# Attention value product: the split-probability matmuls reordered and their wait divided into two

A Trainium2 kernel in raw Bass, reviewed for correctness before it was run.

## The reference

~~~python
import jax, jax.numpy as jnp
from jax import lax
import numpy as np
D_MODEL = 1024
BATCH = 1
SEQ = 1024
DEPTH = 2
N_A_LAYERS = DEPTH // 2
N_B_LAYERS = DEPTH - N_A_LAYERS
CHUNK = 128
SGU_WIDTH = D_MODEL
SGU_GROUPS = 8
SGU_GROUP_DIM = SGU_WIDTH // SGU_GROUPS
HEAD_DIM = 64
N_Q_HEADS = D_MODEL // HEAD_DIM
N_KV_HEADS = 4
Q_PER_KV = N_Q_HEADS // N_KV_HEADS
WINDOW = 128
BLOCK = WINDOW
D_FF = ((8 * D_MODEL // 3 + 255) // 256) * 256
CONV_WIDTH = 3
EPS = 1e-6
kernel_name = "yoco_gmlp_swa_sink_convffn"
def rms_norm(x, g):
    xf = x.astype(jnp.float32)
    y = xf * lax.rsqrt(jnp.mean(xf * xf, axis=-1, keepdims=True) + EPS)
    return (y * g.astype(jnp.float32)).astype(x.dtype)
def alibi_slopes(n_heads):
    h = jnp.arange(1, n_heads + 1, dtype=jnp.float32)
    return jnp.exp2(-8.0 * h / n_heads)
def causal_depthwise_conv(h, w, b):
    c = h.shape[-1]
    y = lax.conv_general_dilated(
        h, w[:, None, :].astype(h.dtype), window_strides=(1,),
        padding=[(CONV_WIDTH - 1, 0)], dimension_numbers=("NWC", "WIO", "NWC"),
        feature_group_count=c)
    return y + b.astype(h.dtype)
def conv_ffn(x, g_norm, w_in, conv_w, conv_b, w_out):
    h = rms_norm(x, g_norm)
    hu = causal_depthwise_conv(h @ w_in, conv_w, conv_b)
    gate, up = jnp.split(hu, 2, axis=-1)
    return (jax.nn.silu(gate) * up) @ w_out
def chunked_sgu(x, g_norm, w_in, g_v, w_s, b_s, w_out):
    b, s, _ = x.shape
    nc = s // CHUNK
    h = rms_norm(x, g_norm)
    z = jax.nn.gelu(h @ w_in, approximate=False)
    u, v = jnp.split(z, 2, axis=-1)
    v = rms_norm(v, g_v).reshape(b, nc, CHUNK, SGU_GROUPS, SGU_GROUP_DIM)
    tril = jnp.tril(jnp.ones((CHUNK, CHUNK), dtype=bool))
    w_causal = jnp.where(tril[None], w_s, 0).astype(v.dtype)
    sv = jnp.einsum("gts,bnsgc->bntgc", w_causal, v) + b_s.T.astype(v.dtype)[None, None, :, :, None]
    y = u.reshape(b, nc, CHUNK, SGU_GROUPS, SGU_GROUP_DIM) * sv
    return y.reshape(b, s, SGU_WIDTH) @ w_out
def to_band(t):
    b, s, hk, hd = t.shape
    blk = t.reshape(b, s // BLOCK, BLOCK, hk, hd)
    prev = jnp.pad(blk[:, :-1], ((0, 0), (1, 0), (0, 0), (0, 0), (0, 0)))
    return jnp.concatenate([prev, blk], axis=2)
def shared_kv(x, g_kv, w_kv, g_k):
    b, s, _ = x.shape
    kv = rms_norm(x, g_kv) @ w_kv
    k, v = jnp.split(kv, 2, axis=-1)
    k = rms_norm(k.reshape(b, s, N_KV_HEADS, HEAD_DIM), g_k)
    v = v.reshape(b, s, N_KV_HEADS, HEAD_DIM)
    return to_band(k), to_band(v)
def swa_sink_attention(x, k_band, v_band, g_norm, w_q, g_q, sinks, w_o):
    b, s, _ = x.shape
    nb = s // BLOCK
    q = (rms_norm(x, g_norm) @ w_q).reshape(b, s, N_Q_HEADS, HEAD_DIM)
    q = rms_norm(q, g_q).reshape(b, nb, BLOCK, N_KV_HEADS, Q_PER_KV, HEAD_DIM)
    logits = jnp.einsum("bntkgd,bnskd->bnkgts", q, k_band).astype(jnp.float32)
    logits = logits * (HEAD_DIM ** -0.5)
    t_idx = jnp.arange(BLOCK)[:, None]
    j_idx = jnp.arange(2 * BLOCK)[None, :]
    dist = t_idx + BLOCK - j_idx
    in_window = (dist >= 0) & (dist < WINDOW)
    first_blk = (jnp.arange(nb) == 0)[:, None, None] & (j_idx < BLOCK)[None]
    mask = in_window[None] & ~first_blk
    slopes = alibi_slopes(N_Q_HEADS).reshape(N_KV_HEADS, Q_PER_KV)
    bias = -slopes[:, :, None, None] * dist.astype(jnp.float32)[None, None]
    logits = jnp.where(mask[None, :, None, None], logits + bias[None, None], -jnp.inf)
    sink = sinks.astype(jnp.float32).reshape(N_KV_HEADS, Q_PER_KV)[None, None, :, :, None, None]
    m = jnp.maximum(jnp.max(logits, axis=-1, keepdims=True), sink)
    p = jnp.exp(logits - m)
    denom = jnp.sum(p, axis=-1, keepdims=True) + jnp.exp(sink - m)
    p = (p / denom).astype(v_band.dtype)
    o = jnp.einsum("bnkgts,bnskd->bntkgd", p, v_band).reshape(b, s, N_Q_HEADS * HEAD_DIM)
    return o @ w_o
def setup_inputs(seed: int = 0) -> dict:
    key = jax.random.key(seed)
    ks = jax.random.split(key, 20)
    def nrm(k, shape, scale):
        return jax.random.normal(k, shape, jnp.float32) * scale
    def gain(k, shape):
        return 1.0 + 0.1 * jax.random.normal(k, shape, jnp.float32)
    qd = N_Q_HEADS * HEAD_DIM
    return {
        "x": nrm(ks[0], (BATCH, SEQ, D_MODEL), 1.0),
        "a_norm": gain(ks[1], (N_A_LAYERS, D_MODEL)),
        "a_w_in": nrm(ks[2], (N_A_LAYERS, D_MODEL, 2 * SGU_WIDTH), D_MODEL ** -0.5),
        "a_v_norm": gain(ks[3], (N_A_LAYERS, SGU_WIDTH)),
        "a_w_s": nrm(ks[4], (N_A_LAYERS, SGU_GROUPS, CHUNK, CHUNK), CHUNK ** -0.5),
        "a_b_s": gain(ks[5], (N_A_LAYERS, SGU_GROUPS, CHUNK)),
        "a_w_out": nrm(ks[6], (N_A_LAYERS, SGU_WIDTH, D_MODEL), SGU_WIDTH ** -0.5),
        "f_norm": gain(ks[7], (DEPTH, D_MODEL)),
        "f_w_in": nrm(ks[8], (DEPTH, D_MODEL, 2 * D_FF), D_MODEL ** -0.5),
        "f_conv_w": nrm(ks[9], (DEPTH, CONV_WIDTH, 2 * D_FF), CONV_WIDTH ** -0.5),
        "f_conv_b": nrm(ks[10], (DEPTH, 2 * D_FF), 0.02),
        "f_w_out": nrm(ks[11], (DEPTH, D_FF, D_MODEL), D_FF ** -0.5),
        "kv_norm": gain(ks[12], (D_MODEL,)),
        "w_kv": nrm(ks[13], (D_MODEL, 2 * N_KV_HEADS * HEAD_DIM), D_MODEL ** -0.5),
        "k_norm": gain(ks[14], (HEAD_DIM,)),
        "b_norm": gain(ks[15], (N_B_LAYERS, D_MODEL)),
        "b_w_q": nrm(ks[16], (N_B_LAYERS, D_MODEL, qd), D_MODEL ** -0.5),
        "b_q_norm": gain(ks[17], (N_B_LAYERS, HEAD_DIM)),
        "b_sinks": nrm(ks[18], (N_B_LAYERS, N_Q_HEADS), 1.0),
        "b_w_o": nrm(ks[19], (N_B_LAYERS, qd, D_MODEL), qd ** -0.5),
    }
def reference(x, a_norm, a_w_in, a_v_norm, a_w_s, a_b_s, a_w_out,
              f_norm, f_w_in, f_conv_w, f_conv_b, f_w_out,
              kv_norm, w_kv, k_norm,
              b_norm, b_w_q, b_q_norm, b_sinks, b_w_o):
    k_band = None
    v_band = None
    for layer in range(DEPTH):
        if layer < N_A_LAYERS:
            i = layer
            x = x + chunked_sgu(x, a_norm[i], a_w_in[i], a_v_norm[i], a_w_s[i], a_b_s[i], a_w_out[i])
        else:
            j = layer - N_A_LAYERS
            x = x + swa_sink_attention(x, k_band, v_band, b_norm[j], b_w_q[j], b_q_norm[j],
                                       b_sinks[j], b_w_o[j])
        x = x + conv_ffn(x, f_norm[layer], f_w_in[layer], f_conv_w[layer], f_conv_b[layer],
                         f_w_out[layer])
        if layer == N_A_LAYERS - 1:
            k_band, v_band = shared_kv(x, kv_norm, w_kv, k_norm)
    return x
_drawn_inputs = setup_inputs
def setup_inputs(seed=0):
    import zlib
    import numpy as np
    out = dict(_drawn_inputs(seed))
    spreads = {}
    factors = {'f_conv_b': 3.245, 'k_norm': 3.597, 'b_norm': 3.514, 'b_q_norm': 3.514, 'b_sinks': 8.0}
    for name, (base, spread) in spreads.items():
        noise = np.random.default_rng([zlib.crc32(name.encode()), seed]).standard_normal(out[name].shape)
        drawn = base * np.exp(spread * noise) if base else spread * noise
        out[name] = __import__('jax').numpy.asarray(drawn.astype(out[name].dtype))
    for name, factor in factors.items():
        out[name] = (out[name] * factor).astype(out[name].dtype)
    return out
~~~

## The kernel before

This version passed the check below.

Parts that the change does not touch are left out, as marked.

~~~python
from contextlib import ExitStack
import concourse.bass as bass
from concourse import mybir
P = 128
D = 1024
T = 1024
KT = D // P
NCH = T // P
HALF = T // 2
HD = 64
NKV = 4
QPK = 4
FF = 2816
FT = FF // P
PAIRS = FT // 2
HB = 1024
RING = 2
EPS = 1e-6
MASKED = 1e30
ALU = mybir.AluOpType
ACT = mybir.ActivationFunctionType
F32 = mybir.dt.float32
F32R = mybir.dt.float32r
AX_X = mybir.AxisListType.X
COL_A_NORM = 0
COL_F_NORM = COL_A_NORM + KT
COL_KV_NORM = COL_F_NORM + 2 * KT
COL_B_NORM = COL_KV_NORM + KT
COL_A_V = COL_B_NORM + KT
COL_QG = COL_A_V + KT
COL_KG = COL_QG + 1
COL_SINK = COL_KG + 1
COL_CONV = COL_SINK + 16
N_PARAM = COL_CONV + 2 * 4 * 2 * FT
R_BANK = ((6, 7), (2, 5), (6, 7), (2, 5))
SPREAD_AT = {0: 0, 1: 2, 3: 4}
LOADS_BEFORE_KV = 4 * KT // 2
ADDED = (0, 14, 30, 44)
OUTS_A = 2 * KT
COLS_A = D // 512
COLS_ALL = (D + 2 * NKV * HD + D) // 512
TILES_A = KT // 2
BANKS_A = OUTS_A // 2
BANKS_B = BANKS_A + NKV * KT
ARENA = 212800
SUB = 4 * P
FIRST = ((0, 0, 1), (0, 1, 2), (0, 2, 4), (1, 0, 2), (1, 2, 4))
FIRST_AT = {0: 1, 1: 2, 4: 3}
RING_F = 7
LEAD = 5
QUADS = 2 * PAIRS
STEPS = 7 * PAIRS
PLAIN_W = 8
PLAIN_P = 16
FW_IN = PLAIN_W + 7 * (QUADS - 2)
FW = FW_IN + STEPS
PROD_IN = PLAIN_P + 7 * (QUADS - 2)
PROD_F = PROD_IN + STEPS
COPIES = 8 + 2 * (QUADS - 2)
ADDS = 5 * (QUADS - 2)
LOADS_F = QUADS // 2
B11, B21, T1, T4, B22, T2, T3, B12 = range(8)
SUMS = ("S1", "S2", "S3", "S4")
RAW = {"A11": 0, "A12": 1, "A22": 3}
PRODUCTS = {"P1": ("A11", B11, 0, True), "P6": ("S2", T2, 1, True), "P2": ("A12", B21, 0, False),
            "P7": ("S3", T3, 1, False), "P5": ("S1", T1, 2, True), "P4": ("A22", T4, 1, False),
            "P3": ("S4", B22, 2, False)}
ORDER = ("P1", "P6", "P2", "P7", "P5", "P4", "P3")
STEADY = [(q, p) for q in range(2) for p in ORDER]
PLAIN_BANK = (((0, 1), (6, 7)), ((3, 4), (2, 1)))
PLAIN_AT = {(0, 0, 0): 1, (0, 1, 0): 2, (1, 0, 0): 3, (1, 1, 0): 4, (0, 0, 1): 5, (0, 1, 1): 6, (1, 0, 1): 7, (1, 1, 1): 8}
TOKENS_BESIDE = ((), (), (0,), (1,), (2,), (3,), (4, 5), (6, 7))
TAIL = 6 * PAIRS
BANKS_U, BANKS_V = (0, 1, 6, 7), (2, 3, 4, 5)
A12, A11, A21, A22 = range(4)
DIRECT = 10
LG_FIRST = 6
V_SLOTS = ((0, 1), (2, 3), (4, 5), (6,), (7,))
OUT_STEPS = ("P2", "P1", "P5", "P6", "P4", "P7", "P3")
OUT_DIRECT = {0: (0, A12), 1: (PAIRS, A11), 4: (2 * PAIRS, A22)}
OUT_SUMMED = {2: 32, 3: 48, 6: 64}
OUT_TARGETS = (((0, 0, 1),), ((0, 0, 1),), ((1, 0, -1), (1, 4, 1)), ((1, 0, 1),), ((0, 4, 1),),
               ((0, 4, -1), (1, 4, -1)), ((1, 0, 1),))
OUT_ADDS = [(s, d, half, first + d, sign) for s in range(7) for d in range(4) for half, first, sign in OUT_TARGETS[s]]
TOKEN_GROUPS = ((0, 4), (4, 8), (8, PAIRS))
PRIOR = (9, 10, 13, 11, 12, 15, 16)
# ... lines 87 to 105 left out
class Count:
    def __init__(self, start=0):
        self.start, self.n, self.i, self.stride, self.first = start, 0, None, 0, 0
    def add(self, k=1):
        self.n += k
        return self.now()
    def now(self, off=0):
        v = self.start + self.n + off
        return v if self.i is None else self.i * self.stride + v
    def some(self):
# ... lines 116 to 123 left out
def build(nc, x_t, w_av, w_au, w_ao, w_f_in, w_f_out, w_kv, w_q, w_o, w_s, b_s, params, c_dram, x_dram, out_t):
    ctx = ExitStack()
    with ctx:
        def sem(name):
            return ctx.enter_context(nc.semaphore(name))
        start = (nc.sbuf_base + 31) // 32 * 32
        plan = [0]
        ctx.enter_context(nc.sbuf_tensor("arena", [P, ARENA // 4], F32))
# ... lines 132 to 212 left out
        slopes = sb("slopes", [P, NKV * QPK], F32)
        vd_hi = sb("vd_hi", [P, NCH, 2, HD], F32R, at)
        vd_lo = sb("vd_lo", [P, NCH, 2, HD], F32R)
        pT_hi = sb("pT_hi", [P, 2, 2, QPK * P], F32R)
        pT_lo = sb("pT_lo", [P, 2, 2, QPK * P], F32R)
        o_hi, o_lo = [], []
        for half in range(2):
# ... lines 220 to 229 left out
        banks = ctx.enter_context(nc.psum_tensor("banks", [P, 8, HALF], F32))
# ... lines 231 to 328 left out
        pT_full = sem("pT_full")
        pT_hi_done = sem("pT_hi_done")
        pT_ready = sem("pT_ready")
        o_full = sem("o_full")
        o_hi_done = sem("o_hi_done")
# ... lines 334 to 554 left out
        def _(pool):
# ... lines 556 to 651 left out
            blk, vds = Count(), Count()
            def q_lower(j, n, off):
                pool.wait_ge(q2_hi_done, blk.now(off))
                nc.gpsimd.tensor_tensor(q2[:, :, 1, :],
                                        q_sb[:, bass.ds(j, 1), n, :].rearrange("p a (h d) -> p (a h) d", d=HD),
                                        q2[:, :, 0, :].bitcast(F32), ALU.subtract).then_inc(q2_ready, 1)
            def v_lower(j, part):
                t = slice(4 * part, 4 * part + 4)
                pool.wait_ge(vd_hi_done, vds.add())
                nc.gpsimd.tensor_tensor(vd_lo[:, t, :, :], twice(vv_sb[:, t, bass.ds(j * HD, HD)]),
                                        vd_hi[:, t, :, :].bitcast(F32), ALU.subtract).then_inc(vd_ready, 1)
            def split(slot):
                pool.wait_ge(w_hi_done[slot], use[slot].add())
# ... lines 665 to 700 left out
        def _(act):
# ... lines 702 to 884 left out
            def ffn(layer, norm):
# ... lines 886 to 888 left out
                conv = COL_CONV + layer * 8 * FT
                def upper(i, n, second=False):
                    q, p = STEADY[n % 14]
                    source = PRODUCTS[p][0]
# ... lines 893 to 905 left out
                def copy(i, q, r, product):
                    act.wait_ge(prod_full, product)
                    act.wait_ge(taps_done, i * 4 + (k0 + 2 * q - 2 - r))
                    nc.scalar.activation(z_part(q, r, 0), banks[:, 3 * q, :], ACT.Copy).then_inc(z_copied, 1)
                def tap(i, q, r, plain=False):
                    if plain:
                        act.wait_ge(z_copied, COPIES * layer + PLAIN_AT[q, r, 1])
# ... lines 913 to 924 left out
                def silu(i, r):
                    act.wait_ge(taps_done, i * 4 + (k0 + 2 - r))
                    nc.scalar.activation(y_row(0, r), y_row(0, r), ACT.Silu).then_inc(silu_done, 1)
                def body(i, more=True, second=False):
                    for q in range(2):
                        n = 7 * q
# ... lines 931 to 1050 left out
                with act.Fori(2, PAIRS - 1) as i:
                    body(i)
                body(PAIRS - 1, False)
                out_phase()
            ffn(0, 1)
# ... lines 1056 to 1091 left out
            o_outs = Count(BANKS_A)
            def q_copy(off, bank=6):
                act.wait_ge(qT_full, blk.now(off))
                nc.scalar.activation(qT[:, :, :].rearrange("p h t -> p (h t)"), flat(bank, 1),
                                     ACT.Copy).then_inc(qT_done, 1)
            def p_upper(m, off=0):
                st = slice(1 if m == 0 else 0, 2)
                act.wait_ge(pT_full, blk.now(off - 1))
                nc.scalar.activation(pT_hi[:, m % 2, st, :], banks[:, 2 + st.start:4, :],
                                     ACT.Copy).then_inc(pT_hi_done, 1)
            def o_upper(m, off=0):
                act.wait_ge(o_full, blk.now(off - 2))
                o_ps = banks[:, 7, :].rearrange("p (m e t) -> p m e t", m=2, e=2)
                for e in range(2):
                    last = nc.scalar.activation(o_hi[m // 4][e * HD:(e + 1) * HD, :, m % 4 * P:(m % 4 + 1) * P],
                                                o_ps[e * HD:(e + 1) * HD, :, e, :], ACT.Copy)
                last.then_inc(o_hi_done, 1)
            def v_upper(j, part):
                t = slice(4 * part, 4 * part + 4)
                nc.scalar.activation(vd_hi[:, t, :, :], twice(vv_sb[:, t, bass.ds(j * HD, HD)]),
                                     ACT.Copy).then_inc(vd_hi_done, 1)
            def keys_upper(bank=0):
# ... lines 1114 to 1224 left out
        def _(dve):
# ... lines 1226 to 1452 left out
            def ffn(layer, norm, beside, ending):
# ... lines 1454 to 1477 left out
                def c21(i, q, end):
                    dve.wait_ge(prod_full, end)
                    nc.vector.tensor_tensor(z_part(q, 1, 0), banks[:, 3 * q + 1, :], z_part(q, 1, 0),
                                            ALU.subtract).then_inc(z_added, 1)
                def c12(i, q, end, part=None):
                    dve.wait_ge(prod_full, end)
                    nc.vector.tensor_tensor(z_part(q, 0, 1), banks[:, 3 * q + 2, :],
                                            z_part(q, 0, 1) if part is None else part,
                                            ALU.subtract).then_inc(z_added, 1)
                def tap_1(i, q, r):
# ... lines 1488 to 1503 left out
                def second_quads():
# ... lines 1505 to 1540 left out
                    for n in (16, 17, 18):
                        lower(1, n)
                def body(i, more=True, early=False):
                    for q in range(2):
                        n = 7 * q
# ... lines 1546 to 1689 left out
                loop(3, PAIRS - 4, [(steps, 4)], body)
                body(PAIRS - 1, False)
                out_phase()
                ending()
# ... lines 1694 to 1754 left out
            sums, sink_exp = small[:, 7, 0:4], small[:, 7, 4:8]
            def p_lower(m, off=0):
                st = slice(1 if m == 0 else 0, 2)
                dve.wait_ge(pT_hi_done, blk.now(off - 1))
                nc.vector.tensor_tensor(pT_lo[:, m % 2, st, :], banks[:, 2 + st.start:4, :],
                                        pT_hi[:, m % 2, st, :].bitcast(F32), ALU.subtract).then_inc(pT_ready, 1)
            def o_lower(m, off=0):
                dve.wait_ge(o_hi_done, blk.now(off - 2))
                o_ps = banks[:, 7, :].rearrange("p (m e t) -> p m e t", m=2, e=2)
                for e in range(2):
                    part = slice(e * HD, (e + 1) * HD)
                    t = slice(m % 4 * P, (m % 4 + 1) * P)
                    last = nc.vector.tensor_tensor(o_lo[m // 4][part, :, t], o_ps[part, :, e, :],
                                                   o_hi[m // 4][part, :, t].bitcast(F32), ALU.subtract)
                last.then_inc(o_ready, 1)
            def add_step_outs(n, which=(0, 1)):
# ... lines 1771 to 1871 left out
            ffn(1, 3, nothing, nothing)
        @block.tensor
        def _(pe):
            use = [Count() for _ in range(RING)]
# ... lines 1876 to 1882 left out
            def mean(norm, half, added):
                pe.wait_ge(sq_added, added)
                for t in range(4):
                    mm = nc.tensor.matmul(banks[:, R_BANK[norm][half], t:t + 1], acc[:, half, t * P:(t + 1) * P],
                                          ones[:, 0:1], start=True, stop=True)
                mm.then_inc(ms_full, 1)
            def spread(norm, half):
                pe.wait_ge(diag_done, SPREAD_AT[norm] + half + 1)
                nc.tensor.matmul(banks[:, R_BANK[norm][half], :], ones[:, :], acc[:, half, :], start=True,
                                 stop=True).then_inc(r_full, 1)
            def h_wait(norm, half, k):
                pe.wait_ge(h_ready[k % 2], 8 * norm_at(norm) + 4 * half + k // 2 + 1)
            def three(out, w_h, w_l, m_h, m_l, start, stop, **kw):
                nc.tensor.matmul(out, w_h, m_h, start=start, stop=False, **kw)
                nc.tensor.matmul(out, w_h, m_l, start=False, stop=False, **kw)
                return nc.tensor.matmul(out, w_l, m_h, start=False, stop=stop, **kw)
            cols = [Count(1), Count(1)]
            def h_tile(h, k, n):
                if isinstance(h, list):
                    return h[n // 4][:, k, n % 4 * P:(n % 4 + 1) * P]
                return h[:, k, n * P:(n + 1) * P]
            def columns(s, h_hi, h_lo, norm=None, beside={}, pieces=False):
                pe.wait_ge(cols_free[s], cols[s].now())
                def piece(n, k):
                    bank, c0, kh, k4 = 4 * s + n // 2, n % 2 * 256, k // 4, k % 4
                    return three(banks[:, bank, c0:c0 + 256], h_tile(h_hi, k, n), h_tile(h_lo, k, n),
                                 w_hi[:, kh, k4 * 256:(k4 + 1) * 256], w_lo[:, kh, k4 * 256:(k4 + 1) * 256],
                                 k == 0 and n % 2 == 0, k == KT - 1, skip_group_check=True)
# ... lines 1911 to 1944 left out
            def rows_half(slot, s, half, h_hi, h_lo, signal=None):
                tok = slice(half * HALF, (half + 1) * HALF)
                for k in range(KT):
                    mm = three(banks[:, 2 * s + half, :], w_hi[:, slot, k * P:(k + 1) * P],
                               w_lo[:, slot, k * P:(k + 1) * P], h_hi[:, k, tok], h_lo[:, k, tok],
                               k == 0, k == KT - 1)
# ... lines 1951 to 1963 left out
            def out_bank(b, pieces):
                if outs[b].some():
                    pe.wait_ge(out_free[b], outs[b].now())
                for n, (w_h, w_l, m_h, m_l) in enumerate(pieces):
                    mm = three(banks[:, 4 + b, :], w_h, w_l, m_h, m_l, n == 0, n == len(pieces) - 1)
                mm.then_inc(out_full[b], 1)
                outs[b].add()
# ... lines 1971 to 1984 left out
            def mix(g):
                pe.wait_ge(vn_ready, g_n.now(1))
                if g_n.some():
                    pe.wait_ge(mix_free, g_n.now())
                w = wst[:, bass.ds(g, 1), :, :].rearrange("p g a t -> p (g a t)")
                for n in range(NCH):
                    to = banks[:, 4 + n // 2, n % 2 * 256:(n % 2 + 1) * 256]
                    nc.tensor.matmul(to, vn_hi[:, n, :], w, start=True, stop=False)
                    mm = nc.tensor.matmul(to, vn_lo[:, n, :], w, start=False, stop=True)
                mm.then_inc(mix_full, 1)
                g_n.add()
            rows(0, 0, h_hi_a, h_lo_a)
            rows_around(1, 1, lambda: mix(0))
            def u_body(i):
                mix(i * 2 + 1)
                rows(0, 0, h_hi_a, h_lo_a)
                mix(i * 2 + 2)
                rows(1, 1, h_hi_a, h_lo_a)
            loop(0, 2, [(use[0], 1), (use[1], 1), (tiles[0], 1), (tiles[1], 1), (g_n, 2)], u_body)
            mix(5)
            rows(0, 0, h_hi_a, h_lo_a)
            mix(6)
            rows_around(1, 1, lambda: mix(7), u_half)
            pe.wait_ge(mix_free, KT)
            def o_step(s, half, k):
                tok = slice(half * HALF, (half + 1) * HALF)
                mm = three(banks[:, 4 + s, :], w_hi[:, s, k * P:(k + 1) * P], w_lo[:, s, k * P:(k + 1) * P],
                           h_hi_a[:, k, tok], h_lo_a[:, k, tok], k == 0, k == KT - 1)
                if k == KT - 1:
                    mm.then_inc(out_full[s], 1)
            def o_tile(s, half, first=False):
                pe.wait_ge(w_ready[s], use[s].add())
                pe.wait_ge(out_free[s], outs[s].now())
                for k in range(KT):
                    if first:
                        pe.wait_ge(y_ready, KT + k + 1)
                    o_step(s, half, k)
                outs[s].add()
            pe.wait_ge(w_ready[0], use[0].add())
            use[1].add()
            for s in range(2):
                outs[s].add()
            for k in range(KT - 1):
                pe.wait_ge(y_ready, k + 1)
                o_step(0, 0, k)
            pe.wait_ge(w_ready[1], use[1].now())
            for k in range(4):
                o_step(1, 0, k)
            pe.wait_ge(y_ready, KT)
            o_step(0, 0, KT - 1)
            for k in range(4, KT):
                o_step(1, 0, k)
            def o_body(half):
                o_tile(0, half)
                o_tile(1, half)
            o_counts = [(use[0], 1), (use[1], 1)] + [(c, 1) for c in outs]
            loop(1, 3, o_counts, lambda i: o_body(0))
            o_tile(0, 1, True)
            mean(1, 0, ADDED[1] + 8)
            o_tile(1, 1)
            spread(1, 0)
            loop(5, 3, o_counts, lambda i: o_body(1))
            def ffn(layer, norm):
                w0, p0, e0, m0 = FW * layer - 6, PROD_F * layer + 2, ADDS * layer - 10, COPIES * layer + 4
                r0, f0 = 32 * layer, 16 * layer
                w2, p2 = FW * layer + FW_IN, PROD_F * layer + PROD_IN
                def plain(q, half, kh):
                    t = ((B11, B21), (B12, B22))[half][kh]
                    for r in range(2):
                        pe.wait_ge(fw_ready, FW * layer + 4 * q + 2 * kh + r + 1)
                    for k in range(4):
                        pe.wait_ge(t_ready, r0 + operand_at(t, k))
                        for r in range(2):
                            b, f = 4 * q + 2 * kh + r, slice(k * P, (k + 1) * P)
                            mm = three(banks[:, PLAIN_BANK[q][half][r], :], plain_hi[b][:, f], plain_lo[b][:, f],
                                       t_hi[t][:, k, :], t_lo[t][:, k, :], kh == 0 and k == 0, kh == 1 and k == 3)
                            if k == 3:
                                mm.then_inc(prod_full, 1)
                plain(0, 0, 0)
                mean(norm, 1, ADDED[norm] + (16 if norm == 1 else 14))
                plain(0, 0, 1)
                spread(norm, 1)
                pe.wait_ge(out_free[0], BANKS_B if layer else BANKS_A)
                plain(1, 0, 0)
                plain(1, 0, 1)
                plain(0, 1, 0)
                pe.wait_ge(z_copied, COPIES * layer + PLAIN_AT[0, 1, 0])
                plain(1, 1, 0)
                plain(0, 1, 1)
                plain(1, 1, 1)
                def part(n, q, p, k):
                    t, bank, start = PRODUCTS[p][1:]
                    f = slice(k * P, (k + 1) * P)
                    return three(banks[:, 3 * q + bank, :], fw_hi[n % RING_F][:, f], fw_lo[n % RING_F][:, f],
                                 t_hi[t][:, k, :], t_lo[t][:, k, :], start and k == 0, k == 3,
                                 skip_group_check=True)
                def operands(i, n):
                    pe.wait_ge(fw_ready, i * 14 + (w0 + n + 1))
                evicted = {(0, "P1"): (0, 0, 0), (0, "P6"): (1, 1, 1), (0, "P5"): (1, 0, 1),
                           (1, "P1"): (1, 0, 0), (1, "P6"): (1, 1, 0)}
                for n in range(14):
                    q, p = STEADY[n]
                    operands(1, n)
                    if (q, p) in evicted:
                        pe.wait_ge(z_copied, COPIES * layer + PLAIN_AT[evicted[q, p]])
                    elif p == "P5":
                        pe.wait_ge(t_scaled, 16 * (layer + 1))
                    elif p == "P2":
                        pe.wait_ge(z_copied, m0 + 4 + 2 * q + 1)
                    else:
                        pe.wait_ge(z_added, e0 + 10 + 5 * q + {"P7": 1, "P4": 2, "P3": 3}[p])
                    for k in range(4):
                        if q == 0:
                            pe.wait_ge(t_ready, r0 + operand_at(PRODUCTS[p][1], k))
                        mm = part(n, q, p, k)
                    mm.then_inc(prod_full, 1)
                def body(i):
                    for n in range(14):
                        q, p = STEADY[n]
                        operands(i, n)
                        if p == "P1":
                            pe.wait_ge(z_copied, i * 4 + (m0 + 2 * q - 2))
                        elif p == "P6":
                            pe.wait_ge(z_added, i * 10 + (e0 + 5 * q - 6))
                        elif p == "P2":
                            pe.wait_ge(z_copied, i * 4 + (m0 + 2 * q + 1))
                        elif p == "P7":
                            pe.wait_ge(z_added, i * 10 + (e0 + 5 * q + 1))
                        elif p == "P5":
                            pe.wait_ge(z_added, i * 10 + (e0 + 5 * q - 5))
                        elif p == "P4":
                            pe.wait_ge(z_added, i * 10 + (e0 + 5 * q + 2))
                        elif p == "P3":
                            pe.wait_ge(z_added, i * 10 + (e0 + 5 * q + 3))
                        for k in range(4):
                            mm = part(n, q, p, k)
                        mm.then_inc(prod_full, 1)
                with pe.Fori(2, PAIRS) as i:
                    body(i)
                c0, a0 = STEPS * layer, 36 * layer
                def out_step(n):
                    s, k = n // PAIRS, n % PAIRS
                    hi, lo = out_slot(n)
                    pe.wait_ge(fw_ready, w2 + n + 1)
                    pe.wait_ge(c_ready, c0 + n + 1)
                    if n == 0:
                        pe.wait_ge(z_copied, COPIES * (layer + 1) - 2)
                        pe.wait_ge(z_added, ADDS * (layer + 1) - 5)
                    elif n == PAIRS:
                        pe.wait_ge(z_copied, COPIES * (layer + 1))
                        pe.wait_ge(z_added, ADDS * (layer + 1))
                    for d in range(4):
                        if s >= 2 and k == 0:
                            pe.wait_ge(f_added, a0 + added(s - 2, d))
                        f = slice(d * P, (d + 1) * P)
                        mm = three(banks[:, (BANKS_U, BANKS_V)[s % 2][d], :], hi[:, f], lo[:, f],
                                   tok_hi[n % 3], tok_lo[n % 3], k == 0 and s not in (3, 5), k == PAIRS - 1,
                                   skip_group_check=True)
                        if k == PAIRS - 1 and d < 3:
                            mm.then_inc(f_full, 1)
                    mm.then_inc(prod_full, 1)
                for n in range(STEPS):
                    out_step(n)
            ffn(0, 1)
            pe.wait_ge(f_added, added(6, 1))
            columns(0, h_hi_b, h_lo_b, 2, {(1, 3): lambda: mean(2, 0, ADDED[2] + 7),
                                           (1, 5): lambda: mean(2, 1, ADDED[2] + 14)})
            pe.wait_ge(rec_done, 2 * 2 + 2)
            blk, grp = Count(), Count()
            def keys_first():
                pe.wait_ge(consts_done, 2)
                pe.wait_ge(cols_free[1], cols[1].now())
                keys_transpose(4)
            def v_slot(half, slot):
                kh, n = slot // 4, 4 * half + slot % 4
                to = banks[:, 6 - 2 * half + slot % 4 // 2, n % 2 * 256:(n % 2 + 1) * 256]
                for k in range(4 * kh, 4 * kh + 4):
                    w = slice(k % 4 * 256, (k % 4 + 1) * 256)
                    mm = three(to, h_tile(h_hi_b, k, n), h_tile(h_lo_b, k, n), w_hi[:, kh, w], w_lo[:, kh, w],
                               k == 0 and n % 2 == 0, k == KT - 1, skip_group_check=True)
                if half and slot == 3:
                    mm.then_inc(cols_half, 1)
                elif slot == 7:
                    mm.then_inc(cols_full[1], 1)
            def q_transpose(off, bank=6):
                pe.wait_ge(q2_ready, blk.now(off))
                for h in range(QPK):
                    mm = nc.tensor.transpose(banks[:, bank, h * P:(h + 1) * P],
                                             q2[:, h, :, :].rearrange("p a d -> p (a d)").bitcast(F32),
                                             ident[:, :])
                mm.then_inc(qT_full, 1)
            def logits(n, off):
                pe.wait_ge(qT_done, blk.now(off))
                if n:
                    pe.wait_ge(lg_done, blk.now(off - 1))
                k0 = max(n - 1, 0) * P
                for h in range(QPK):
                    to = banks[:, h // 2, h % 2 * 256:(h % 2 + 1) * 256]
                    nc.tensor.matmul(to, qT[:, h, :], kT_hi[:, k0:k0 + 256], start=True, stop=False)
                    mm = nc.tensor.matmul(to, qT[:, h, :], kT_lo[:, k0:k0 + 256], start=False, stop=True)
                mm.then_inc(lg_full, 1)
            def weighted(m, off=0, wait_o=True):
                pe.wait_ge(pT_ready, blk.now(off - 1))
                if wait_o:
                    pe.wait_ge(o_ready, blk.now(off - 2))
                if m in (0, 4):
                    pe.wait_ge(vd_ready, grp.now() * 2 - (1 if m == 0 else 0))
                keys = (1,) if m == 0 else (0, 1)
                for b in keys:
                    v = m - 1 + b
                    mm = three(banks[:, 7, :], vd_hi[:, v, :, :].rearrange("p a d -> p (a d)"),
                               vd_lo[:, v, :, :].rearrange("p a d -> p (a d)"),
                               pT_hi[:, m % 2, b, :], pT_lo[:, m % 2, b, :], b == keys[0], b == 1)
                mm.then_inc(o_full, 1)
            def p_transpose(block, m, prior=True):
                pe.wait_ge(p_done, blk.now())
                if prior:
                    pe.wait_ge(pT_ready, blk.now(-1))
                for b in ((1,) if m == 0 else (0, 1)):
                    for h in range(QPK):
                        mm = nc.tensor.transpose(banks[:, 2 + b, h * P:(h + 1) * P],
                                                 lg_of(block)[:, m % 2, h, b, :], ident[:, :])
                mm.then_inc(pT_full, 1)
            def attn_out(half, dt):
                pair_out(dt % 2, dt // 4, dt % 4, o_hi[half], o_lo[half])
            def step_out(n, which):
                half, dt = step_outs(n)[which]
                if which == 0:
                    if n == 1 or n == 7:
                        slot = 1 if n == 1 else 0
                        pe.wait_ge(w_ready[slot], use[slot].add())
                    if n == 3 or n == 7:
                        pe.wait_ge(o_ready, blk.now(-3))
                attn_out(half, dt)
            def keys_transpose(bank=0):
                pe.wait_ge(kdup_done, grp.add())
                for n in range(NCH):
                    mm = nc.tensor.transpose(banks[:, bank + n // 4, n % 4 * P:(n % 4 + 1) * P],
                                             kdup[:, n, :, :].rearrange("p a d -> p (a d)"), ident[:, :])
                mm.then_inc(kT_full, 1)
            def core(j):
                for n in range(NCH):
                    block, more = NCH * j + n, j + 1 < NKV
                    last = n == NCH - 1
                    if block == 1:
                        pe.wait_ge(cols_free[1], 1 + COLS_ALL)
                    if more or not last:
                        q_transpose(2, 2 if block == 0 else 6)
                    if block < len(V_SLOTS):
                        for slot in V_SLOTS[block]:
                            v_slot(1, slot)
                    if j == 0 and last:
                        pe.wait_ge(cols_free[1], 2 + COLS_ALL)
                    if j or last:
                        step_out(n, 0)
                        step_out(n, 1)
                    if last and more:
                        pe.wait_ge(lg_done, blk.now(1))
                        keys_transpose()
                    if j == 0 and not last:
                        logits(n + 1, 2)
                    if block:
                        p_transpose(block - 1, (n - 1) % NCH, block > 1)
                    if j and not last:
                        logits(n + 1, 2)
                    if block >= 2:
                        weighted((n - 2) % NCH, 0, block > 2)
                    if last and more:
                        pe.wait_ge(kT_ready, grp.now())
                        logits(0, 2)
                    blk.add()
            columns(1, h_hi_b, h_lo_b)
            columns(0, h_hi_b, h_lo_b)
            columns(1, h_hi_b, h_lo_b)
            columns(0, h_hi_b, h_lo_b, None, {(0, 4): keys_first})
            pe.wait_ge(cols_free[1], cols[1].now())
            for kh in range(2):
                pe.wait_ge(w_ready[kh], use[kh].add())
                for n in range(4):
                    v_slot(0, 4 * kh + n)
                    if (kh, n) == (1, 2):
                        pe.wait_ge(cols_free[0], cols[0].now())
                        q_transpose(1, 2)
            pe.wait_ge(kT_ready, grp.now())
            logits(0, 1)
            for j in range(NKV):
                core(j)
            step_out(0, 0)
            step_out(0, 1)
            p_transpose(NCH * NKV - 1, 7)
            weighted(6)
            blk.add()
            step_out(1, 0)
            step_out(1, 1)
            weighted(7)
            blk.add()
            step_out(2, 0)
            step_out(2, 1)
            pe.wait_ge(o_ready, blk.now(-2))
            for dt in range(KT):
                attn_out(1, dt)
                if dt == 3:
                    mean(3, 0, ADDED[3] + 7)
                if dt == 5:
                    spread(3, 0)
            ffn(1, 3)
def kernel(**inputs):
    import numpy as np
    import concourse.bacc as bacc
    from concourse.bass_utils import run_bass_kernel_spmd
    a = {k: np.asarray(v) for k, v in inputs.items()}
    def by_features(w):
        return w.reshape(KT, P, -1, P).transpose(2, 1, 0, 3).reshape(-1, P, HB)
    def by_columns(w):
        return w.reshape(2, 4, P, -1, 256).transpose(3, 0, 2, 1, 4).reshape(-1, P, HB)
    def by_inputs(w):
        return w.reshape(-1, 2, P, 2, 512).transpose(0, 3, 2, 1, 4).reshape(-1, P, HB)
    def by_quads(w):
        return w.reshape(2, 4, P, 2, PAIRS, 2, P).transpose(4, 3, 2, 5, 0, 1, 6).reshape(-1, P, 4 * SUB)
    def by_blocks(w):
        b = w.reshape(2, PAIRS, P, 2, 512)
        return np.stack([b[1, :, :, 0], b[0, :, :, 0], b[0, :, :, 1], b[1, :, :, 1]], 2).reshape(PAIRS, P, 4 * SUB)
    def per_tile(g):
        return g.reshape(-1, P).T
    conv = [per_tile(c) for layer in range(2) for c in (*a["f_conv_w"][layer], a["f_conv_b"][layer])]
    params = np.concatenate(
        [per_tile(a["a_norm"]), per_tile(a["f_norm"]), per_tile(a["kv_norm"]), per_tile(a["b_norm"]),
         per_tile(a["a_v_norm"]), np.tile(a["b_q_norm"].reshape(HD, 1), (2, 1)),
         np.tile(a["k_norm"].reshape(HD, 1), (2, 1)), np.tile(a["b_sinks"].reshape(1, -1), (P, 1)), *conv], 1)
    w_in = a["a_w_in"][0]
    arrays = {
        "x_t": a["x"][0].T,
        "w_av": by_columns(w_in[:, D:]),
        "w_au": by_features(w_in[:, :D]),
        "w_ao": by_features(a["a_w_out"][0]),
        "w_f_in": np.concatenate([by_quads(w) for w in a["f_w_in"]]),
        "w_f_out": np.concatenate([by_blocks(w) for w in a["f_w_out"]]),
        "w_kv": by_columns(a["w_kv"]),
        "w_q": by_columns(a["b_w_q"][0]),
        "w_o": by_inputs(a["b_w_o"][0]),
        "w_s": a["a_w_s"][0].transpose(2, 0, 1).reshape(P, -1),
        "b_s": a["a_b_s"][0].reshape(-1),
        "params": params,
    }
    nc = bacc.Bacc("TRN2", target_bir_lowering=False, num_devices=1)
    feeds, args = {}, []
    for name, array in arrays.items():
        feeds[f"in_{name}"] = np.ascontiguousarray(array)
        args.append(nc.dram_tensor(f"in_{name}", array.shape, F32, kind="ExternalInput").ap())
    args.append(nc.dram_tensor("c_scratch", (2 * FT, P, T), F32).ap())
    args.append(nc.dram_tensor("x_scratch", (2, P, KT, HALF), F32).ap())
    args.append(nc.dram_tensor("out_t", (D, T), F32, kind="ExternalOutput").ap())
    build(nc, *args)
    result = run_bass_kernel_spmd(nc, [feeds], core_ids=[0])
    return np.ascontiguousarray(result.results[0]["out_t"].T).reshape(1, T, D)
~~~

## The change

The weighted-value product sums three split-precision matmuls per key block in PSUM bank 7. Two of them need only the upper part of the transposed probabilities, so they can start once ScalarE has written that part. The change runs those products first behind `pT_hi_done`. It waits on `pT_ready` only before the products that read the lower part.

~~~diff
--- before.py
+++ after.py
@@ -2183,19 +2183,24 @@
                     nc.tensor.matmul(to, qT[:, h, :], kT_hi[:, k0:k0 + 256], start=True, stop=False)
                     mm = nc.tensor.matmul(to, qT[:, h, :], kT_lo[:, k0:k0 + 256], start=False, stop=True)
                 mm.then_inc(lg_full, 1)
             def weighted(m, off=0, wait_o=True):
-                pe.wait_ge(pT_ready, blk.now(off - 1))
+                pe.wait_ge(pT_hi_done, blk.now(off - 1))
                 if wait_o:
                     pe.wait_ge(o_ready, blk.now(off - 2))
                 if m in (0, 4):
                     pe.wait_ge(vd_ready, grp.now() * 2 - (1 if m == 0 else 0))
                 keys = (1,) if m == 0 else (0, 1)
+                def v_of(part, b):
+                    return part[:, m - 1 + b, :, :].rearrange("p a d -> p (a d)")
                 for b in keys:
-                    v = m - 1 + b
-                    mm = three(banks[:, 7, :], vd_hi[:, v, :, :].rearrange("p a d -> p (a d)"),
-                               vd_lo[:, v, :, :].rearrange("p a d -> p (a d)"),
-                               pT_hi[:, m % 2, b, :], pT_lo[:, m % 2, b, :], b == keys[0], b == 1)
+                    nc.tensor.matmul(banks[:, 7, :], v_of(vd_hi, b), pT_hi[:, m % 2, b, :], start=b == keys[0],
+                                     stop=False)
+                    nc.tensor.matmul(banks[:, 7, :], v_of(vd_lo, b), pT_hi[:, m % 2, b, :], start=False, stop=False)
+                pe.wait_ge(pT_ready, blk.now(off - 1))
+                for b in keys:
+                    mm = nc.tensor.matmul(banks[:, 7, :], v_of(vd_hi, b), pT_lo[:, m % 2, b, :], start=False,
+                                          stop=b == 1)
                 mm.then_inc(o_full, 1)
             def p_transpose(block, m, prior=True):
                 pe.wait_ge(p_done, blk.now())
                 if prior:
~~~

## The check

The check is the build for the chip, then a run in the instruction-level simulator with its race detector on. The run must end, and the outputs must be finite and agree with the reference within bounds. The ways it can end:

A. it passes
B. a data race: two accesses to the same memory (SBUF, PSUM or DRAM) that nothing orders, a PSUM bank conflict among them
C. a semaphore race: a wait that different increments can meet, or an increment or clear that is not ordered with a wait and can change what the wait sees
D. deadlock or hang: instructions wait on each other for ever, whether the build finds the cycle, the simulator stops, or the run times out
E. NaN or inf turns up in an output or on the way
F. wrong values: finite, but they differ from the reference by more than the check allows
G. a read of memory that was never written or still holds another tile's data, or an access out of bounds
H. the build refuses the kernel: no space, an operand or instruction that the hardware rules do not allow, or a check of the builder such as low-precision accumulation
I. the chip stops the program with an error

## The review, before the run

**Upper-part reads, the place of least trust.** The first matmuls now read `pT_hi[:, m % 2, b, :]` behind `pe.wait_ge(pT_hi_done, blk.now(off - 1))`. The only visible increment is in `p_upper`, attached to the activation that writes that slice, once per block. VectorE's `p_lower` already waits on the same semaphore with the same `blk.now(off - 1)` form.

In the core, iteration `block` runs `weighted` for block−2, whose upper part completes as increment number block−1. The wait asks for block−1, so the number matches.

In the tail, `weighted(6)` runs at `blk` = 32 and asks for 31. `weighted(7)` runs at 33 and asks for 32, the last increment. For `m == 0`, `p_upper` fills only slot 1, and `keys = (1,)` reads only slot 1.

**What the old early wait also ordered.** `pT_ready` carried VectorE's progress into TensorE before bank 7 was written.
- In the core, `p_transpose(block - 1, ..., block > 1)` comes earlier in the same iteration. It already waits `pT_ready` for `blk.now(-1)`, the same value. The VectorE ordering therefore still precedes every in-core `weighted`, including the first, which runs at block 2 with `wait_o` false.
- The tail's `weighted(6)` is likewise covered by `p_transpose(NCH * NKV - 1, 7)`, which waits for 31.
- Only the last `weighted(7)` really starts earlier.

**Bank 7.** For that last call, `pe.wait_ge(o_ready, blk.now(off - 2))` asks for 31. That is the completion of `o_lower` for block 30, the previous tenant. `o_lower` waited on `o_hi_done`, so ScalarE's read of the bank is ordered too. The new writes cannot meet a reader.

**Banks 2 and 3.** `p_lower` may still be reading them while the early products run, but those products write bank 7 only. The Trainium skill's PSUM page places a collision within a single bank and quadrant, so the overlap is legal. The next writer of bank 2 is `mean(3, 0, ...)`, which follows the retained `pT_ready >= 32`.

**Lower-part reads.** `pT_lo` is read only after `pe.wait_ge(pT_ready, blk.now(off - 1))`, placed before the second loop.

**Reuse of `pT_hi` and `pT_lo`.** `p_upper(m + 2)` needs the `pT_full` of a transpose that TensorE issues after `weighted(m)`. Matmuls finish in order, so the slot is free. `p_lower(m + 2)` follows that `p_upper`.

**Value operands.** The `vd_ready` wait for `m in (0, 4)` stays ahead of both loops. `o_full` is still incremented by the very last matmul. Any later overwrite of `vd_hi` or `vd_lo` that is ordered through it still covers every read.

**Accumulation flags.**
- With two keys the sequence is start on key 0 upper×upper, then five matmuls without start. Stop falls on key 1's lower product.
- With one key it is start, middle, stop.
- No other PE matmul falls in between, so the group check sees one group on bank 7. A wait inside an open group already occurs in `out_step`.

**Terms and indices.** `three` forms `w_h*m_h`, `w_h*m_l` and `w_l*m_h`. The new loops form the same three products for each key. `v_of` uses `m - 1 + b`, the same tile as the old `v`. For `m == 0`, `b == 1` it is tile 0, so no index is negative. Only the fp32 summation order differs.

**Deadlock.** `pT_hi_done` precedes `pT_ready` in the existing chain, `p_upper` then `p_lower`. TensorE therefore waits on nothing it did not already wait on transitively. The required transpose is issued before each `weighted`.

**Semaphore soundness.** The wait is a cumulative threshold on one ScalarE incrementer, and no clear is visible. Two engines waiting on the same semaphore do not consume it.

**Build.** Operands, dtypes and shapes match those used before, and there is no new allocation.

Chances: A 95%, B 1.5%, C 0.8%, D 0.7%, E 0.3%, F 0.7%, G 0.4%, H 0.5%, I 0.1%.
Forecast: A

## The result

The version passed the check. It also gave the right result on a Trainium2 chip.

## An earlier try

An earlier version of this change failed with a data race:

~~~text
PsumBankConflict: PSUM bank conflict (core 0): PE WRITE(banks) and the earlier DVE READ(banks) both use PSUM bank 0, partitions 0-31, and nothing orders them: the earlier instruction is DVE instruction #1076 and engine PE is only synchronized with DVE instructions through #1071. Two engines may not access one 2048-byte PSUM bank within the same 32-partition quadrant at the same time, reads included and whether or not their bytes overlap (here partitions 0-127 on DVE and 0-127 on PE): the bank is one single-ported RAM per partition and the hardware does not arbitrate. On trn2 the NEFF runs to completion and NRT reports TRAINIUM_NC_ERROR_TYPE_PSUM_COLLISION (NRT_EXEC_COMPLETED_WITH_ERR, code 1004), a colliding read can return corrupted data and a colliding Activation or DVE write is mostly dropped; measured for every pairing of a PE write, an Activation read or write and a DVE read or write in one block, clean across quadrants and across banks. Order the two with a semaphore wait, or put them on different banks. (neuron-cc's scheduler fences such pairs, in a pass concourse does not run; Tile serializes the accesses to each PSUM bank.)
[cut]
~~~

From that version to this one:

~~~diff
--- before.py
+++ after.py
@@ -2172,29 +2172,22 @@
                     mm = nc.tensor.transpose(banks[:, bank, h * P:(h + 1) * P],
                                              q2[:, h, :, :].rearrange("p a d -> p (a d)").bitcast(F32),
                                              ident[:, :])
                 mm.then_inc(qT_full, 1)
             def logits(n, off):
                 pe.wait_ge(qT_done, blk.now(off))
                 if n:
                     pe.wait_ge(lg_done, blk.now(off - 1))
                 k0 = max(n - 1, 0) * P
-                if n == 0:
-                    pe.wait_ge(kT_hi_done, grp.now())
-                to = [banks[:, h // 2, h % 2 * 256:(h % 2 + 1) * 256] for h in range(QPK)]
                 for h in range(QPK):
-                    nc.tensor.matmul(to[h], qT[:, h, :], kT_hi[:, k0:k0 + 256], start=h % 2 == 0, stop=False,
-                                     skip_group_check=True)
-                if n == 0:
-                    pe.wait_ge(kT_ready, grp.now())
-                for h in range(QPK):
-                    mm = nc.tensor.matmul(to[h], qT[:, h, :], kT_lo[:, k0:k0 + 256], start=False, stop=True,
-                                          skip_group_check=True)
+                    to = banks[:, h // 2, h % 2 * 256:(h % 2 + 1) * 256]
+                    nc.tensor.matmul(to, qT[:, h, :], kT_hi[:, k0:k0 + 256], start=True, stop=False)
+                    mm = nc.tensor.matmul(to, qT[:, h, :], kT_lo[:, k0:k0 + 256], start=False, stop=True)
                 mm.then_inc(lg_full, 1)
             def weighted(m, off=0, wait_o=True):
                 pe.wait_ge(pT_hi_done, blk.now(off - 1))
                 if wait_o:
                     pe.wait_ge(o_ready, blk.now(off - 2))
                 if m in (0, 4):
                     pe.wait_ge(vd_ready, grp.now() * 2 - (1 if m == 0 else 0))
                 keys = (1,) if m == 0 else (0, 1)
                 def v_of(part, b):
@@ -2256,32 +2249,34 @@
                     if j == 0 and not last:
                         logits(n + 1, 2)
                     if block:
                         p_transpose(block - 1, (n - 1) % NCH, block > 1)
                     if j and not last:
                         logits(n + 1, 2)
                     if block >= 2:
                         weighted((n - 2) % NCH, 0, block > 2)
                     if last and more:
+                        pe.wait_ge(kT_ready, grp.now())
                         logits(0, 2)
                     blk.add()
             columns(1, h_hi_b, h_lo_b)
             columns(0, h_hi_b, h_lo_b)
             columns(1, h_hi_b, h_lo_b)
             columns(0, h_hi_b, h_lo_b, None, {(0, 4): keys_first})
             pe.wait_ge(cols_free[1], cols[1].now())
             for kh in range(2):
                 pe.wait_ge(w_ready[kh], use[kh].add())
                 for n in range(4):
                     v_slot(0, 4 * kh + n)
                     if (kh, n) == (1, 2):
                         pe.wait_ge(cols_free[0], cols[0].now())
                         q_transpose(1, 2)
+            pe.wait_ge(kT_ready, grp.now())
             logits(0, 1)
             for j in range(NKV):
                 core(j)
             step_out(0, 0)
             step_out(0, 1)
             p_transpose(NCH * NKV - 1, 7)
             weighted(6)
             blk.add()
             step_out(1, 0)
~~~

## Which parts matter

Each of these was run through the same check:

- the change without its part at lines 2187 to 2187 (from `pe.wait_ge(pT_ready, blk.now(off - 1))`) of the kernel before: passed the check
- the change without its part at lines 2193 to 2197 (from `for b in keys:`) of the kernel before: passed the check

## Why

Besides the value operands, whose wait is unchanged, the changed function touches three kinds of memory, and each has its own order in the printed code.

**Upper part of the probabilities.** `p_upper` fills `pT_hi` and raises `pT_hi_done` on that same activation. In core iteration `block`, `weighted` serves attention block `block` − 2 and asks for `blk.now(-1)` = `block` − 1, the increment of that block. In the tail, `blk` is 32 for `weighted(6)`, which asks for 31, and 33 for `weighted(7)`, which asks for 32. PE issues 32 block transposes, so 32 is the last value to be expected. A slip to `blk.now(off)` would make `weighted(7)` ask for 33 and hang.

**Lower part.** `pe.wait_ge(pT_ready, blk.now(off - 1))` stands before the loop that reads `pT_lo`. The runs show it is not the only order. The version without the part at lines 2193 to 2197 waits for `pT_hi_done` alone, reads `pT_lo` through the old `three` calls, and passed.

In the core, and for `weighted(6)`, the printed code explains this. `p_transpose` waits `pe.wait_ge(pT_ready, blk.now(-1))` earlier on PE, with the same value. For `weighted(7)` no printed line asks for `pT_ready` 32 in that version. The likely cover is `pe.wait_ge(o_ready, blk.now(off - 2))`, if VectorE runs the last `p_lower` before that `o_lower`, or an `out_free` wait inside `pair_out`. Those lines are left out, so this is not settled.

**Bank 7.** The wait on `o_ready` stays before the first matmul. For `weighted(7)` it asks for 31, which is `o_lower` of block 30, the last reader of the old contents. Without this wait the early products could write over sums still being read (not run).

**Banks still being read.** `p_lower` reads banks 2 and 3, while `weighted` writes bank 7. The upper products therefore cannot collide in PSUM with the subtraction of the lower part.

The earlier try had the same `weighted`, and it also split `logits` in the same way. It released the first logits of a group on `kT_hi_done`. Logits write `banks[:, h // 2, ...]`, banks 0 and 1, and `keys_transpose()` with its default `bank=0` also uses banks 0 and 1. The tool reported a PE write and an unordered DVE read, both in bank 0. The DVE read is most likely the lower-part subtraction for the keys, although that code is left out. On that reading, `kT_ready` there meant both that the lower operand was finished and that the PSUM source was free. Restoring `logits` and both `kT_ready` waits removed the conflict. Those lines were restored together, so their separate effect is not run.

**Accumulation.** `start=b == keys[0]` starts the bank once, for one key or for two. The Trainium skill's page "PSUM — Partial Sum Buffer" says a starting matmul clears the written-bits of the whole bank in its quadrants. `start=True` for each key would thus make key 1 overwrite the upper products of key 0, and `start=b == 0` would leave `m == 0` with no start (neither run). The three products per key are unchanged; only the order of summation differs.

The version with line 2187 restored also passed, as expected: its first wait is stricter and its second becomes redundant. No run measures whether the change saves time.

## On a chip

This version also gave the right result on a Trainium2 chip, so nothing about its values stays open for that run. The Trainium skill's page "PSUM — Partial Sum Buffer" says the chip does not arbitrate bank collisions, so the safety rests on the semaphore order in the code and not on one run's timing.

## The review in hindsight

The forecast was right. The deciding step was asking what the old wait ordered besides the operand: "`pT_ready` carried VectorE's progress into TensorE before bank 7 was written." The review then put the reader's banks (2 and 3) against the written bank (7) and found them disjoint. The same question, asked of `logits`, points at the failure of the earlier try.

One statement was too strong: "Only the last `weighted(7)` really starts earlier." The run without the part at lines 2193 to 2197 has no `pT_ready` wait inside `weighted`, yet the race detector accepted its reads of `pT_lo`. The waits that order those reads come before the first matmul of that call, and the same waits stand there in the final version. So, as the detector sees it, `weighted(7)` also starts after the last `p_lower`.

The review had itself quoted the `o_ready` wait for 31 and could have said that an earlier start depends on where VectorE puts `p_lower` and `o_lower`, which the printed code does not show. The slip concerns speed and leaves the verdict untouched.

## What to carry to other kernels

When a wait is weakened from a late stage to an earlier one, list everything the late semaphore stood for: the finished operand, and also the release of the PSUM bank the late stage was reading. In this kernel the split of `weighted` passed, where the early matmuls write another bank and where, as the detector saw it, other waits already ordered the late stage before them; the split of `logits` was reported as a bank conflict, where the logits shared bank 0 with a VectorE read. Check too whether an earlier wait on the same engine already implies the late stage; then the split cannot start the work sooner.
